# A change to a kernel

A Trainium2 kernel in raw Bass. Each change is traced through the code before it is run; then its result is given, and at the end why.

## The inputs

From the reference program:

~~~python
D_MODEL = 1024
BATCH = 1
SEQ = 256
DEPTH = 1
DEC_BATCH = 8
DEC_SEQ = 4
PAST_LEN = 2048
PAGE_SIZE = 128
D_MIX = D_MODEL
D_RET = D_MIX // 2
D_MOBA = D_MIX - D_RET
RET_HEADS = 4
RET_DK = D_RET // RET_HEADS
RET_DV = D_RET // RET_HEADS
RET_CHUNK = 128
MOBA_HEADS = 8
MOBA_HD = D_MOBA // MOBA_HEADS
MOBA_BLOCK = 256
MOBA_TOPK = 3
MOBA_Q_BLOCK = 64
N_EXPERTS = 32
TOP_K = 4
D_FF = D_MODEL
SWIGLU_LIMIT = 7.0
SWIGLU_ALPHA = 1.702
ROPE_BASE = 10000.0
EPS = 1e-5
D_IN = 4 * D_RET + 3 * D_MOBA
SPLIT_POINTS = (D_RET, 2 * D_RET, 3 * D_RET, 4 * D_RET, 4 * D_RET + D_MOBA, 4 * D_RET + 2 * D_MOBA)
NEG = -1e30
kernel_name = 'hymba_retention_moba_moe_step'
_drawn_inputs = setup_inputs
def setup_inputs(seed: int = 0) -> dict:
    key = jax.random.key(seed)
    ks = jax.random.split(key, 18)
    f32 = jnp.float32
    n_pages = PAST_LEN // PAGE_SIZE
    n_used = DEC_BATCH * n_pages
    n_phys = n_used + n_used // 4
    def nrm(k, shape, s):
        return jax.random.normal(k, shape, f32) * s
    return {
        'x_prompt': nrm(ks[0], (BATCH, SEQ, D_MODEL), 1.0),
        'x_sample': nrm(ks[1], (DEC_BATCH, DEC_SEQ, D_MODEL), 1.0),
        'cache_k': nrm(ks[2], (DEPTH, n_phys, PAGE_SIZE, MOBA_HEADS, MOBA_HD), 1.0),
        'cache_v': nrm(ks[3], (DEPTH, n_phys, PAGE_SIZE, MOBA_HEADS, MOBA_HD), 1.0),
        'state_ret': nrm(ks[4], (DEPTH, DEC_BATCH, RET_HEADS, RET_DK, RET_DV), 0.3),
        'page_table': jax.random.permutation(ks[5], n_phys)[:n_used].reshape(DEC_BATCH, n_pages).astype(jnp.int32),
        'norm1_g': 1.0 + nrm(ks[6], (DEPTH, D_MODEL), 0.02),
        'w_in': nrm(ks[7], (DEPTH, D_MODEL, D_IN), D_MODEL ** -0.5),
        'ret_norm_g': 1.0 + nrm(ks[8], (DEPTH, D_RET), 0.02),
        'w_out': nrm(ks[9], (DEPTH, D_MIX, D_MODEL), D_MIX ** -0.5),
        'norm2_g': 1.0 + nrm(ks[10], (DEPTH, D_MODEL), 0.02),
        'router_w': nrm(ks[11], (DEPTH, D_MODEL, N_EXPERTS), D_MODEL ** -0.5),
        'router_b': nrm(ks[12], (DEPTH, N_EXPERTS), 0.01),
        'w_gate_up': nrm(ks[13], (DEPTH, N_EXPERTS, D_MODEL, 2 * D_FF), D_MODEL ** -0.5),
        'b_gate_up': nrm(ks[14], (DEPTH, N_EXPERTS, 2 * D_FF), 0.01),
        'w_down': nrm(ks[15], (DEPTH, N_EXPERTS, D_FF, D_MODEL), D_FF ** -0.5),
        'b_down': nrm(ks[16], (DEPTH, N_EXPERTS, D_MODEL), 0.01),
        'final_norm_g': 1.0 + nrm(ks[17], (D_MODEL,), 0.02),
    }
def setup_inputs(seed=0):
    import zlib
    import numpy as np
    out = dict(_drawn_inputs(seed))
    spreads = {}
    factors = {'b_gate_up': 8.0, 'b_down': 8.0, 'final_norm_g': 2.853}
    for name, (base, spread) in spreads.items():
        noise = np.random.default_rng([zlib.crc32(name.encode()), seed]).standard_normal(out[name].shape)
        drawn = base * np.exp(spread * noise) if base else spread * noise
        out[name] = __import__('jax').numpy.asarray(drawn.astype(out[name].dtype))
    for name, factor in factors.items():
        out[name] = (out[name] * factor).astype(out[name].dtype)
    return out
~~~

## The kernel

This version passes the check below. Parts that the changes do not touch are left out, as marked.

~~~python
from contextlib import ExitStack
import numpy as np
import concourse.bass as bass
from concourse import mybir
F32 = mybir.dt.float32
I32 = mybir.dt.int32
U32 = mybir.dt.uint32
ALU = mybir.AluOpType
ACT = mybir.ActivationFunctionType
AXX = mybir.AxisListType.X
P = 128
D = 1024
KC = D // P
LP = 256
NS = 32
SEQS = 8
PAGES = 16
TILES = 3
# ... lines 19 to 45 left out
def shape_constants():
# ... lines 47 to 88 left out
    put("seq_mask", (seq[:, None] == np.arange(SEQS)[None]) * 1.0)
# ... lines 90 to 98 left out
    table, at = {"late": (first_late, 0)}, 0
# ... lines 100 to 106 left out
    def bank(self):
        return self.banks[self.n % 2]
# ... lines 109 to 126 left out
def build_kernel(nc, t, table, outs):
    with ExitStack() as ctx:
        def sem(name):
            return ctx.enter_context(nc.semaphore(name))
        ncols = table["late"][0]
        late_cols = sum(c for _, c in table.values()) - ncols
        WORDS = 53176
        arena = ctx.enter_context(nc.sbuf_tensor("arena", [P, WORDS], F32))
        psum = ctx.enter_context(nc.psum_tensor("psum", [P, 8, 512], F32))
        def at(start, *dims):
            flat = arena[:, start:start + int(np.prod(dims))]
            if len(dims) == 1:
                return flat
            names = "abcd"[:len(dims)]
            return flat.rearrange(f"p ({' '.join(names)}) -> p {' '.join(names)}",
                                  **dict(zip(names, dims)))
        gate_slot = [at(WSLOT * place, 2, F2) for place in PLACE]
        down_slot = [at(WSLOT * place, 4, D) for place in PLACE]
        win = at(0, 3, KC, 512)
        state = at(12288, SEQS, RH, P)
        DN = 16384
        kt_sb = at(DN, 2, 4 * 512)
        x_sb = at(DN + 4096, TILES, D)
        s_prompt = at(DN, 24, P)
        pt_prompt = at(12288, 24, P)
        rq_t = at(DN, RH, TOK)
        rk_t = at(DN + 1152, RH, TOK)
        z_rg = at(DN + 3072, TILES, 512)
        turn_2 = at(DN + 4608, TILES, RH, 64)
        z_rv = at(DN + 5376, TILES, 512)
        q_dec = at(DN + 6912, 2, RH, P)
        KV = DN + 8192
# ... lines 159 to 165 left out
        gain = at(cur, 28); cur += 28
        gain_in = at(cur, P); cur += P
        stat = at(cur, 64); cur += 64
# ... lines 169 to 171 left out
        page_all = at(cur, SEQS * PAGES).bitcast(I32)
        v_rows = at(cur, SEQS, PAGES // 2).bitcast(U32); cur += SEQS * PAGES
# ... lines 174 to 179 left out
        h_t = at(HT, KC, TOK)
        Z = cur; cur += 4608
# ... lines 182 to 186 left out
        mv_s = at(cur, 512); cur += 512
        SR = cur; cur += 4096
        s_raw = at(SR, 2, PAGES * P)
        Q = cur; cur += 3328
        mq_t = at(Q, 4, TOK)
        mk_t = at(Q + 1152, 4, TOK)
        qk = at(Q + 2304, 2, 16, NS)
        MX = cur; cur += 2304
        mix_t = at(MX, KC, TOK)
        gain2_in = at(SR + 256, 256)
        q_own = at(MX + D, 2, 4, NS)
        k_rows = at(MX + D + 256, 2 * PAGES).bitcast(U32)
# ... lines 199 to 205 stand in the diff
        out_s0, out_s1 = mv_s, pt_sb[:, 0, :]
        assert cur <= WORDS, cur
        tmp = at(Q, TILES, RH, P)
        sc_p = at(Q + 1536, 2, RH, P)
        st1 = at(Q + 2560, RH, P)
        sc_s = at(Q + 3072, RH, NS)
        qdm = at(HT, RH, SEQS, 36)
# ... lines 213 to 219 stand in the diff
        hn = at(Z, TILES, D)
        out2 = at(Z + 3072, D)
        y_quarters = at(Z + 4096, 256)
        gain_quarters = at(SR + 2048, 256)
        same_row = at(SR + 2304, P)
        xt = at(HT, KC, P)
        g_sb = at(HT + 1024, 512)
        l_sb = at(HT + 1536, 512)
        sg_sb = at(PT, 512)
        a_sb = at(PT + 512, 512)
        at_sb = mv_s.rearrange("p (q t) -> p q t", q=4)
# ... lines 231 to 241 left out
        y_out = hn
# ... lines 243 to 254 left out
        before = at(Q + 1114, 2, 64)
# ... lines 256 to 267 left out
        rw = at(C0 + table["cos"][0], KC, E)
        rb = at(C0 + table["cos"][0] + KC * E, E)
        assert (KC + 1) * E <= table["cos"][1] + table["sin"][1]
        bgu = at(C0 + table["cos"][0] + (KC + 1) * E, 2, 512)
        assert table["cos"][0] + (KC + 1) * E + 1024 <= table["valid"][0]
        x_p = t["x_prompt"][0].rearrange("(t p) d -> p t d", p=P)
        x_s = t["x_sample"].rearrange("s i d -> (s i) d")
        w_in = t["w_in"][0].rearrange("(k p) e -> p k e", p=P)
        w_out = t["w_out"][0].rearrange("(k p) e -> p k e", p=P)
# ... lines 277 to 280 left out
        n_phys = cv.shape[0] // 64
        BLOCKS = [4, 5, 6, 0, 1, 2, 3]
        SLOT = [0, 1, 2, 0, 1, 2, 0]
        late_in, st2_stored = sem("late_in"), sem("st2_stored")
        consts_in, tables_in, gains_in, pages_in, router_in = map(sem, (
            "consts_in", "tables_in", "gains_in", "pages_in", "router_in"))
        x_in = [sem(f"x_in{i}") for i in range(TILES)]
        win_in = [sem(f"win_in{i}") for i in range(3)]
        v_in = [sem(f"v_in{i}") for i in range(3)]
        k_in = [sem(f"k_in{i}") for i in range(4)]
        v_rows_ready = sem("v_rows_ready")
# ... lines 292 to 298 stand in the diff
        x_rms, x_rstd, x_scaled = map(sem, ("x_rms", "x_rstd", "x_scaled"))
        own_full, own_ready = sem("own_full"), sem("own_ready")
        s_evac = sem("s_evac")
        soft_bias, probs_ready, own_probs = map(sem, ("soft_bias", "probs_ready", "own_probs"))
        v_used, o_norm = sem("v_used"), sem("o_norm")
        p_bias, p_exp, p_probs = map(sem, ("p_bias", "p_exp", "p_probs"))
        mvs_ready, mk_stored, mv_stored = map(sem, ("mvs_ready", "mk_stored", "mv_stored"))
        rot_done, kdec_ready, qdec_ready, vblk_ready = map(sem, (
            "rot_done", "kdec_ready", "qdec_ready", "vblk_ready"))
        state_new, state_stored, st2_ready = map(sem, ("state_new", "state_stored", "st2_ready"))
        sig_ready, var_ready, std_ready, ret_ready = map(sem, (
            "sig_ready", "var_ready", "std_ready", "ret_ready"))
        wo_full, y_zero, y_ready, y_std, y_rstd, hn_ready = map(sem, (
            "wo_full", "y_zero", "y_ready", "y_std", "y_rstd", "hn_ready"))
        lg_full, d4_ready, e4_ready, gates_ready, rank_full = map(sem, (
            "lg_full", "d4_ready", "e4_ready", "gates_ready", "rank_full"))
        gt_full, rank_ready, moe_zero = map(sem, ("gt_full", "rank_ready", "moe_zero"))
        over_ready, work_ready = sem("over_ready"), sem("work_ready")
        wt_in = [sem(f"wt_in{i}") for i in range(RING)]
        w_used, u_read, esel_ready, hn_copied, quarters_ready = map(sem, (
            "w_used", "u_read", "esel_ready", "hn_copied", "quarters_ready"))
        glu_ready, sigm_ready, a_ready, at_full, at_ready, out_ready = map(sem, (
            "glu_ready", "sigm_ready", "a_ready", "at_full", "at_ready", "out_ready"))
        comb_full, comb_added, sgt_full, sgt_ready = map(sem, (
            "comb_full", "comb_added", "sgt_full", "sgt_ready"))
        lin_ready, selg_eq, qdm_zero = sem("lin_ready"), sem("selg_eq"), sem("qdm_zero")
        sel_ready, selg_ready, xt_full, xt_ready = map(sem, (
            "sel_ready", "selg_ready", "xt_full", "xt_ready"))
        picked_ready = sem("picked_ready")
        sq_ready, f_rstd, yo_ready, stored = map(sem, ("sq_ready", "f_rstd", "yo_ready", "stored"))
        y_placed, out_half, half_in, final_full, sq_quarters = map(sem, (
            "y_placed", "out_half", "half_in", "final_full", "sq_quarters"))
        mark = {}
# ... lines 332 to 343 left out
        def _(pe):
            A = Ring((0, 1), a_full, a_empty)
            V = Ring((2, 3), d_full, d_empty)
            mm, tr = nc.tensor.matmul, nc.tensor.transpose
            def transposes(ring, blocks, rows=P):
                ring.wait_empty(pe)
                b = ring.bank()
                col = 0
                for src in blocks:
                    m = src.shape[1]
                    last = tr(psum[0:m, b, col:col + rows], src, ident[0:rows, 0:rows])
                    col += rows
                return ring.filled(last)
# ... lines 357 to 360 left out
            def stay_awake(bank, times):
                for _ in range(times):
                    mm(psum[:, bank, :].rearrange("p (a b) -> p a b", a=4), ident,
                       ident.unsqueeze(1).broadcast_to([P, 4, P]), start=True, stop=True)
            pe.wait_ge(consts_in, 16)
            stay_awake(5, 2)
# ... lines 367 to 372 left out
            for tile in range(2):
                stay_awake(5, 2)
# ... lines 375 to 377 left out
            stay_awake(5, 2)
            pe.wait_ge(x_scaled, 1)
            n_x = transposes(A, [x_sb[0:NS, 2, k * P:(k + 1) * P] for k in range(KC)], NS)
            pe.wait_ge(a_empty, n_x)
            pe.wait_ge(d_empty, V.n)
            def sample_part(b):
# ... lines 384 to 386 left out
                for k in range(KC):
                    for j in range(4):
                        last = mm(psum[NS * j:NS * (j + 1), A.bank(), 0:P],
                                  h_t[:, k, LP:TOK], w[:, k, j * P:(j + 1) * P],
                                  start=k == 0, stop=k == KC - 1)
# ... lines 392 to 407 left out
            def prompt_part(b, tile):
# ... lines 409 to 414 left out
                for k in range(KC):
                    last = mm(psum[:, bank, :], h_t[:, k, tile * P:(tile + 1) * P],
                              w[:, k, :], start=k == 0, stop=k == KC - 1)
                    if k == KC - 1:
                        n = A.filled(last)
                    for u in range(first + units * k // KC, first + units * (k + 1) // KC):
# ... lines 421 to 426 left out
            stay_awake(5, 2)
# ... lines 428 to 435 left out
            mark["z1"] = [(a_empty, mk)]
            pe.wait_ge(a_empty, mq)
            slot_transposes(0)
            prompt_part(2, 0)
            pe.wait_ge(a_empty, mk)
# ... lines 441 to 443 left out
            pe.wait_ge(a_empty, mkt[2])
# ... lines 445 to 451 left out
            mark["z2"] = [(a_empty, mv)]
# ... lines 453 to 456 left out
            mark["z3"] = [(a_empty, n_rq)]
# ... lines 458 to 461 left out
            mark["z4"] = [(a_empty, n_rk)]
            def p_transposes(v):
# ... lines 464 to 467 left out
                mark[f"pt{v}"] = (a_full, n)
                return n
            def own_transposes(g):
                pe.wait_ge(own_probs, g + 1)
                V.wait_empty(pe)
                tr(psum[0:NS, V.bank(), 0:P], own_s[:, g, :], ident)
                pe.wait_ge(o_recip, g + 1)
                for s in range(4):
                    last = mm(psum[NS * s:NS * (s + 1), V.bank(), P:P + 1], ident[:, s::4], sm[:, g, 50:51],
                              start=True, stop=True)
                return V.filled(last)
            def values(v, n_pt, n_own=None):
                g, q = v // 4, v % 4
                pe.wait_ge(a_empty, n_pt)
                if q == 0:
                    pe.wait_ge(s_evac, 8)
                    pe.wait_ge(d_empty, n_own)
                    pe.wait_ge(mvs_ready, 1)
                    for s in range(4):
                        mm(psum[NS * s:NS * (s + 1), 6 + g, :], pt_own[0:NS, g, s::4],
                           mv_s[0:NS, :], start=True, stop=False, skip_group_check=True)
                for x in range(2):
                    n = 2 * v + x
                    pe.wait_ge(v_in[n % 3], 64 * (n // 3 + 1))
                    for r in range(2):
                        for s in range(4):
                            j = 2 * x + r
                            last = mm(psum[NS * s:NS * (s + 1), 6 + g, :],
                                      pt_sb[:, v % 2, j * P + s:(j + 1) * P:4],
                                      v_raw(n)[:, s, 512 * r:512 * (r + 1)], start=False,
                                      stop=q == 3 and j == 3, skip_group_check=True)
                    last.then_inc(v_used, 1)
            def o_transposes(g):
                pe.wait_ge(o_norm, g + 1)
                n = transposes(V, [o_sb[g][:, c * P:(c + 1) * P] for c in range(4)])
                mark[f"o_t{g}"] = (d_full, n)
# ... lines 504 to 507 left out
            mark["z5"] = [(a_empty, n_rv)]
            pt = p_transposes(0)
            po = own_transposes(0)
# ... lines 511 to 520 left out
            values(0, pt, po)
            prompt_part(6, 0)
            pt = p_transposes(1)
            values(1, pt)
# ... lines 525 to 527 left out
            mark["z6"] = [(a_empty, n_rg)]
            pt = p_transposes(2)
            values(2, pt)
# ... lines 531 to 534 left out
            pe.wait_ge(a_empty, A.n)
            pe.wait_ge(d_empty, V.n)
            pe.wait_ge(a_empty, mv)
# ... lines 538 to 561 left out
            rt.append((A, transposes(A, [q_dec[:, 0, c, :] for c in range(4)])))
            rt.append((V, transposes(V, [q_dec[0:NS, 1, c, :] for c in range(4)], NS)))
            mark["ret_t"] = [(A.full, A.n), (V.full, V.n)]
            pt = p_transposes(3)
            values(3, pt)
            evacuated(rt)
            sc = []
            for tile in range(3):
                w = COLS[tile]
                lo = tile * P
                V.wait_empty(pe)
                for h in range(RH):
# ... lines 574 to 579 stand in the diff
                ring.wait_empty(pe)
                for h in range(RH):
                    last = mm(psum[:, ring.bank(), h * P:(h + 1) * P], k_dec[:, tile, h, :],
                              z_rv[:, tile, h * P:(h + 1) * P], start=True, stop=True)
                n = ring.filled(last)
                if tile == 0:
# ... lines 586 to 596 stand in the diff
                              win[:, (7 + half) % 3, k, :], start=k == 4, stop=k == 3,
                              skip_group_check=True)
                return last
            def output_sample(half):
                A.wait_empty(pe)
                for k in range(KC):
                    for j in range(4):
                        last = mm(psum[NS * j:NS * (j + 1), A.bank(), 0:P], mix_t[:, k, LP:TOK],
                                  win[:, (7 + half) % 3, k, j * P:(j + 1) * P],
                                  start=k == 0, stop=k == KC - 1)
                mark[f"w_out_s{half}"] = (a_empty, A.filled(last))
            def retention_output(tile):
# ... lines 609 to 616 left out
                mark["ret_out"] = (a_empty, A.filled(last))
            def sample_retention_output():
                A.wait_empty(pe)
                o = [psum[NS * h:NS * (h + 1), A.bank(), 0:P] for h in range(RH)]
                for h in range(RH):
                    mm(o[h], sc_s[0:NS, h, :], z_rv[0:NS, 2, h * P:(h + 1) * P],
                       start=True, stop=False, skip_group_check=True)
                for s in range(SEQS):
                    for h in range(RH):
                        last = mm(o[h], qdm_flat[:, h, NS * s:NS * (s + 1)], state[:, s, h, :],
                                  start=False, stop=s == SEQS - 1, skip_group_check=True)
                A.filled(last)
# ... lines 629 to 634 stand in the diff
                    V.wait_empty(pe)
                    last = mm(psum[:, V.bank(), :], k_dec[0:NS, 2, h, :],
                              v_blk[0:NS, 4 * half:4 * half + 4, :], start=True, stop=True)
                    V.filled(last)
                mark[f"vblk{h}"] = (V.full, V.n)
            attention, retention = range(4, 8), range(4)
            pe.wait_ge(s_evac, 8)
            evacuated(prompt_mix)
            pe.wait_ge(win_in[1], 16 * 3)
            sample_state(0)
            pt = p_transposes(6)
            values(6, pt)
            sample_state(1)
            output_part(0, 0, 4, attention)
            pe.wait_ge(a_empty, n_st1)
# ... lines 650 to 652 left out
            output_part(1, 0, 5, attention)
# ... lines 654 to 656 left out
            output_part(0, 1, 6, attention)
            sample_state(3)
            pt = p_transposes(7)
            values(7, pt)
# ... lines 661 to 667 left out
            def logits(tile):
                w = COLS[tile]
                for k in range(KC):
                    last = mm(psum[0:w, LOGITS[tile], E * tile:E * (tile + 1)], h2_t[:, k, tile * P:tile * P + w],
                              rw[:, k, :], start=k == 0, stop=k == KC - 1)
                return last
            def norm_transposes(tile):
                for ring, k0 in ((A, 0), (V, 4)):
                    transposes(ring, [hn[:, tile, k * P:(k + 1) * P] for k in range(k0, k0 + 4)])
            evacuated(ret_mix[:1])
            output_part(0, 0, 4, retention).then_inc(wo_full, 1)
            output_part(0, 1, 6, retention).then_inc(wo_full, 1)
            pe.wait_ge(a_empty, A.n)
            pe.wait_ge(d_empty, V.n)
            output_sample(0)
# ... lines 683 to 703 stand in the diff
            pe.wait_ge(late_in, 16)
            def count(tile, lhs, src, **flags):
                return mm(psum[:, 5, E * tile:E * (tile + 1)], lhs, picked[:, src, :],
                          skip_group_check=True, **flags)
            pe.wait_ge(picked_ready, 2)
            count(0, earlier, 0, start=True, stop=True)
# ... lines 710 to 716 stand in the diff
            def gather(n, kk):
                pe.wait_ge(sel_ready, n + 1)
                for m in range(2):
                    for bank in range(2):
                        cols = slice(512 * bank + 256 * kk + m, 512 * bank + 256 * (kk + 1), 2)
                        o = psum[:, 6 + bank, P * (2 * kk + m):P * (2 * kk + m + 1)]
                        for tile in range(2):
                            mm(o, hn[:, tile, cols], sel[:, tile].rearrange("p a b -> p (a b)"),
                               start=tile == 0, stop=False, skip_group_check=True)
                    for bank in range(2):
                        cols = slice(512 * bank + 256 * kk + m, 512 * bank + 256 * (kk + 1), 2)
                        o = psum[:, 6 + bank, P * (2 * kk + m):P * (2 * kk + m + 1)]
                        rows = slice(NS * bank, NS * (bank + 1))
                        last = mm(o, hn[rows, 2, cols], sel[rows, 2].rearrange("p a b -> p (a b)"),
# ... lines 731 to 763 left out
            def combine_last(m):
# ... lines 765 to 779 left out
                mm(psum[:, 5, 0:1], same_row, stat[:, 52:53],
# ... lines 781 to 890 left out
            stay_awake(V.bank(), 1)
# ... lines 892 to 901 left out
            stay_awake(4, 2)
            pe.wait_ge(bias_in, 48)
# ... lines 904 to 930 left out
        def _(act):
            A = Ring((0, 1), a_full, a_empty)
# ... lines 933 to 947 left out
            def evacuate_scaled(dst, w, tile, chunks, gains):
                A.wait_full(act)
                for n, k in enumerate(chunks):
                    ins = copy(dst[:, k, tile * P:tile * P + w],
                               psum[:, A.bank(), n * w:(n + 1) * w], scale=gains[:, k:k + 1])
                A.emptied(ins)
# ... lines 954 to 960 left out
            def square(tile):
                r = COLS[tile]
                act.wait_ge(x_in[tile], 16)
                link(nc.scalar.activation(at(MX, D)[0:r], x_sb[0:r, tile, :], ACT.Square,
                                          accum_out=stat[0:r, tile:tile + 1]))
            def square_root(tiles):
                nc.scalar.activation(stat[:, 3 + tiles.start:3 + tiles.stop], stat[:, tiles], ACT.Sqrt,
# ... lines 968 to 971 left out
            copy(x_sb[0:NS, 2, :], x_sb[0:NS, 2, :], scale=stat[0:NS, 8:9]).then_inc(x_scaled, 1)
            act.wait_ge(d_empty, 1)
            evacuate_scaled(h_t, P, 0, range(4), gain)
            evacuate_scaled(h_t, P, 1, range(4), gain)
            evacuate_scaled(h_t, NS, 2, range(KC), gain)
# ... lines 977 to 981 left out
            def evacuate_block(dst, tile=0):
                A.wait_full(act)
                A.emptied(copy(dst[:, tile, :], psum[:, A.bank(), :], scale=stat[:, 6 + tile:7 + tile]))
# ... lines 985 to 1015 left out
            act.wait_ge(a_empty, A.n)
# ... lines 1017 to 1030 left out
            act.wait_ge(a_empty, A.n)
            copy(mv_s[0:NS, :], z[0:NS, 2, 2, :]).then_inc(mvs_ready, 1)
# ... lines 1033 to 1086 left out
            nc.scalar.activation(stat[:, 36:48], stat[:, 24:36], ACT.Sqrt, scale=1.0 / P,
                                 bias=const("eps")).then_inc(std_ready, 1)
            evacuate_pt(7)
            evacuate_scaled(mix_t, P, 0, range(4), gain[:, 16:20])
            evacuate_scaled(mix_t, NS, 2, range(4), gain[:, 16:20])
            def root(n, tile):
                act.wait_ge(y_ready, n + 1)
                link(nc.scalar.activation(hn[:, tile, :], y[:, tile, :], ACT.Square,
                                          accum_out=stat[:, 9 + tile:10 + tile]))
                nc.scalar.activation(stat[:, 12 + tile:13 + tile], stat[:, 9 + tile:10 + tile], ACT.Sqrt,
                                     scale=1.0 / D, bias=const("eps")).then_inc(y_std, 1)
            def scaled(n, tile):
                act.wait_ge(y_rstd, n + 1)
                copy(hn[:, tile, :], y[:, tile, :], scale=stat[:, 15 + tile:16 + tile])\
                    .then_inc(hn_ready, 1)
            root(0, 0)
            evacuate_sample(out_s0[0:NS, :])
            evacuate_sample(out_s1[0:NS, :])
            scaled(0, 0)
# ... lines 1106 to 1115 stand in the diff
            act.wait_ge(d4_ready, 1)
            nc.scalar.activation(top_w, top_w, ACT.Exp).then_inc(e4_ready, 1)
            def gathered(n):
                act.wait_ge(xt_full, n + 1)
                for k in range(KC):
                    ins = copy(xt[:, k, :], psum[:, 6 + k // 4, P * (k % 4):P * (k % 4 + 1)],
                               scale=gain[:, 20 + 4 * (k % 2) + k // 2:21 + 4 * (k % 2) + k // 2])
                ins.then_inc(xt_ready, 1)
            def pair(n, ahead):
                for e in range(2):
                    act.wait_ge(glu_ready, n * 2 + (e + 1))
                    nc.scalar.activation(sg_sb, g_sb, ACT.Sigmoid, scale=ALPHA).then_inc(sigm_ready, 1)
# ... lines 1128 to 1139 left out
            def last_pair(n):
# ... lines 1141 to 1148 left out
                nc.scalar.activation(stat[:, 63:64], stat[:, 9:10], ACT.Sqrt, scale=1.0 / D, bias=const("eps"))
# ... lines 1150 to 1165 left out
            def root_last(tile, total):
                nc.scalar.activation(stat[:, 53 + tile:54 + tile], total, ACT.Sqrt,
                                     scale=1.0 / D, bias=const("eps")).then_inc(sq_ready, 1)
            act.wait_ge(final_full, 1)
            nc.scalar.activation(squares[:, 0:256], psum[:, 0, 0:256], ACT.Square,
                                 accum_out=stat[:, 52:53]).then_inc(sq_quarters, 1)
            act.wait_ge(final_full, 2)
            root_last(2, psum[:, 5, 0:1])
            for tile in range(2):
                act.wait_ge(final_full, 3 + tile)
                link(nc.scalar.activation(squares.rearrange("p (a b) -> p a b", a=2), token_sum(tile), ACT.Square,
                                          accum_out=stat[:, 50 + tile:51 + tile]))
                root_last(tile, stat[:, 50 + tile:51 + tile])
        @block.vector
        def _(dve):
            V = Ring((2, 3), d_full, d_empty)
# ... lines 1182 to 1195 left out
            def evacuate_scaled(dst, w, tile, chunks, gains):
                V.wait_full(dve)
                for n, k in enumerate(chunks):
                    ins = v.tensor_scalar(dst[:, k, tile * P:tile * P + w],
                                          psum[:, V.bank(), n * w:(n + 1) * w],
                                          gains[:, k:k + 1], None, ALU.mult)
                V.emptied(ins)
# ... lines 1203 to 1207 left out
            evacuate(gain, width=28)
            dve.wait_ge(pages_in, 16)
            for s in range(4):
                part = slice(32 * s, 32 * (s + 1))
                ins = v.tensor_scalar(k_rows[part].rearrange("p (g n) -> p g n", g=2),
                                      page_all[part].rearrange("p (g s n) -> p s g n", g=2, s=4)[:, s],
                                      32.0, const("lane")[part, 0:1], ALU.mult, ALU.add)
            ins.then_inc(k_rows_ready, 1)
            dve.wait_ge(x_rms, 1)
            v.reciprocal(stat[:, 8:9], stat[:, 5:6]).then_inc(x_rstd, 1)
            dve.wait_ge(d_empty, 1)
            evacuate_scaled(h_t, P, 0, range(4, 8), gain)
            evacuate_scaled(h_t, P, 1, range(4, 8), gain)
            dve.wait_ge(x_rms, 2)
            v.reciprocal(stat[:, 6:8], stat[:, 3:5]).then_inc(x_rstd, 1)
# ... lines 1223 to 1237 left out
            for j in range(2):
                part = slice(64 * j, 64 * (j + 1))
                ins = v.tensor_scalar(v_rows_new[part], page_all[part].rearrange("p (s m two) -> p s m two", s=SEQS, two=2)
                                      [:, :, :, j], 64.0, const("lane")[part, 1:2], ALU.mult, ALU.add)
# ... lines 1242 to 1251 left out
            def choose(g):
# ... lines 1253 to 1263 left out
                link(v.tensor_tensor(eq, eq, const("before8").rearrange("p (j i) -> p j i", j=8), ALU.mult))
                link(v.tensor_tensor(gt, gt, eq, ALU.add))
                link(v.reduce_sum(w[:, 16:24], gt, axis=AXX))
                link(v.tensor_scalar(bias, w[:, 16:24], 2.5, NEG, ALU.is_gt, ALU.mult))
# ... lines 1268 to 1271 left out
                link(v.tensor_scalar(w[:, 32:33], w[:, 33:34], -SCALE, None, ALU.mult))
                v.tensor_scalar(bias, bias, w[:, 32:33], None, ALU.add).then_inc(soft_bias, 1)
            def normalise(g):
                dve.wait_ge(v_used, 8 * (g + 1))
                v.tensor_scalar(o_sb[g], psum[:, 6 + g, :], sm[:, g, 51:52], None, ALU.mult).then_inc(o_norm, 1)
# ... lines 1277 to 1290 left out
            def evacuate_own(g):
                w = sm[:, g, :]
                V.wait_full(dve)
                v.tensor_copy(w[:, 51:52], psum[:, V.bank(), P:P + 1])
                V.emptied(v.tensor_copy(pt_own[0:NS, g, :], psum[0:NS, V.bank(), 0:P]))
# ... lines 1296 to 1305 left out
            def rotate(w, waits):
# ... lines 1307 to 1309 left out
                v.tensor_tensor(turn_1, x1, sin, ALU.mult)
                link(v.tensor_tensor(turn_2, x2, sin, ALU.mult))
                v.tensor_tensor(x1, x1, cos, ALU.mult)
                link(v.tensor_tensor(x2, x2, cos, ALU.mult))
# ... lines 1314 to 1318 left out
            evacuate_own(0)
# ... lines 1320 to 1334 left out
            dve.wait_ge(d_empty, n)
            v.reduce_max(pm[:, 0:8], s_prompt[:, 0:8, :], axis=AXX)
            link(v.reduce_max(pm[:, 8:16], s_prompt[:, 8:24, :].rearrange("p (h b) t -> p h (b t)", h=8), axis=AXX))
            v.tensor_scalar(pm[:, 16:32], pm[:, 0:16], -SCALE, None, ALU.mult).then_inc(p_bias, 1)
# ... lines 1339 to 1341 left out
            v.tensor_tensor(q_dec, rot_q[:, 1:3], qd[:, 1:3].unsqueeze(3).broadcast_to([P, 2, RH, P]),
                            ALU.mult).then_inc(qdec_ready, 1)
            dve.wait_ge(p_exp, 1)
            link(v.reciprocal(pm[:, 48:64], pm[:, 32:48]))
            v.tensor_tensor(s_prompt[:, 0:8, :], s_prompt[:, 0:8, :],
                            pm[:, 48:56].unsqueeze(2).broadcast_to([P, 8, P]), ALU.mult)
            s1 = s_prompt[:, 8:24, :].rearrange("p (h b) t -> p h (b t)", h=8)
            v.tensor_tensor(s1, s1, pm[:, 56:64].unsqueeze(2).broadcast_to([P, 8, LP]), ALU.mult)\
# ... lines 1350 to 1361 left out
            v.tensor_tensor(k_dec, rot_k, kd.unsqueeze(3).broadcast_to([P, TILES, RH, P]),
                            ALU.mult).then_inc(kdec_ready, 1)
            evacuate_t(rq_t, 1)
            evacuate_t(rk_t, 1)
            evacuate_t(rk_t, 2)
            dve.wait_ge(qdm_zero, 1)
            V.wait_full(dve)
            V.emptied(v.tensor_copy(
                qdm[:, :, :, 0:4],
                psum[:, V.bank(), 0:P].rearrange("p (h s i) -> p h s i", h=RH, s=SEQS)))
            for tile in range(2):
                V.wait_full(dve)
                V.emptied(v.tensor_tensor(sc_p[:, tile].rearrange("p h t -> p (h t)"), psum[:, V.bank(), :],
                                          const("decay"), ALU.mult))
# ... lines 1376 to 1381 stand in the diff
                ins = v.scalar_tensor_tensor(st2[:, h, :], st1[:, h, :], GAMMA[h] ** P,
# ... lines 1383 to 1389 stand in the diff
                for half in range(2):
                    V.wait_full(dve)
                    s = state[:, 4 * half:4 * half + 4, h, :]
                    V.emptied(v.scalar_tensor_tensor(
                        s, s, GAMMA[h] ** 4, psum[:, V.bank(), :].rearrange("p (s d) -> p s d", s=4),
                        ALU.mult, ALU.add))
            dve.wait_ge(state_in, 16)
            new_states(0)
            new_states(1)
            ro, tm = (w.rearrange("p t h d -> p (t h) d") for w in (ret_o, tmp))
            dve.wait_ge(*mark["ret_out"])
            red = pm[:, 0:12]
            link(v.reduce_sum(red, ro, axis=AXX))
            link(v.tensor_scalar(red, red, 1.0 / P, None, ALU.mult))
            link(v.tensor_tensor(ro, ro, red.unsqueeze(2).broadcast_to([P, 12, P]), ALU.subtract))
            link(v.tensor_tensor(tm, ro, ro, ALU.mult))
            link(v.reduce_sum(stat[:, 24:36], tm, axis=AXX))
# ... lines 1407 to 1409 left out
            zg = z_rg.rearrange("p t (h d) -> p (t h) d", h=RH)
            sg = sig_g.rearrange("p t h d -> p (t h) d")
            link(v.tensor_tensor(sg, sg, zg, ALU.mult))
            link(v.tensor_tensor(ro, ro, sg, ALU.mult))
            dve.wait_ge(std_ready, 1)
            link(v.reciprocal(red, stat[:, 36:48]))
            v.tensor_tensor(tm, ro, red.unsqueeze(2).broadcast_to([P, 12, P]), ALU.mult)\
                .then_inc(ret_ready, 1)
            new_states(3)
            dve.wait_ge(d_empty, V.n)
            dve.sem_inc(state_new, 1)
# ... lines 1421 to 1427 stand in the diff
                v.reciprocal(stat[:, 15 + tile:16 + tile], stat[:, 12 + tile:13 + tile]).then_inc(y_rstd, 1)
            dve.wait_ge(wo_full, 1)
            v.tensor_tensor(y[:, 0, lo], psum[:, 4, :], y[:, 0, lo], ALU.add)
# ... lines 1431 to 1436 stand in the diff
            v.tensor_tensor(y[0:NS, 2, hi], out_s1[0:NS, :], y[0:NS, 2, hi], ALU.add).then_inc(y_ready, 1)
            inverse(1, 2)
# ... lines 1439 to 1448 stand in the diff
                wide = [P, TILES, 2, SLOTS]
                r = rankm[:, :, bass.ds(first, 2)].unsqueeze(3).broadcast_to(wide)
                i = slots.unsqueeze(1).unsqueeze(1).broadcast_to(wide)
                if not gated:
                    v.tensor_tensor(dst, i, r, ALU.is_equal).then_inc(sel_ready, 1)
                    return
                v.tensor_tensor(dst, i, r, ALU.is_equal).then_inc(selg_eq, 1)
                dve.wait_ge(selg_eq, n + 1)
                w = gates[:, :, bass.ds(first, 2)].unsqueeze(3).broadcast_to(wide)
                v.tensor_tensor(dst, dst, w, ALU.mult).then_inc(selg_ready, 1)
            dve.wait_ge(moe_zero, 1)
            dve.wait_ge(router_in, 32)
            dve.wait_ge(late_in, 16)
            for tile in (0, 2, 1):
                w = COLS[tile]
                dve.wait_ge(lg_full, 2 if tile == 1 else 1)
# ... lines 1465 to 1472 left out
                if tile == 2:
                    link(ins)
                    ins = v.tensor_scalar(picked[:, tile, :], picked[:, tile, :],
                                          const("valid")[:, 2:3], None, ALU.mult)
# ... lines 1477 to 1480 left out
            link(v.tensor_scalar(picked_off, picked, -BIG, BIG, ALU.mult, ALU.add))
# ... lines 1482 to 1494 left out
            link(v.reduce_sum(stat[:, 56:59], top_w, axis=AXX))
            link(v.reciprocal(stat[:, 59:62], stat[:, 56:59]))
            link(v.tensor_tensor(top_w, top_w, stat[:, 59:62].unsqueeze(2).broadcast_to([P, TILES, 4]), ALU.mult))
            link(v.tensor_tensor(hotw12, hot12,
                                 top_w.rearrange("p t k -> p (t k)").unsqueeze(2).broadcast_to([P, 12, E]),
                                 ALU.mult))
            link(v.reduce_sum(gates[:, :, 0:E], hotw.rearrange("p t k e -> p t e k"), axis=AXX))
            v.tensor_tensor(gates[:, :, 0:E], gates[:, :, 0:E], valid, ALU.mult).then_inc(gates_ready, 1)
# ... lines 1503 to 1514 left out
            def pair(n, ahead, gates_of_both_first=False):
                for e in range(2):
# ... lines 1517 to 1526 left out
                    v.scalar_tensor_tensor(l_sb, l_sb, 1.0, g_sb, ALU.add, ALU.mult)\
# ... lines 1528 to 1530 left out
                    v.tensor_tensor(a_sb, l_sb, sg_sb, ALU.mult).then_inc(a_ready, 1)
# ... lines 1532 to 1571 left out
            dve.wait_ge(fg_in, 16)
# ... lines 1573 to 1577 left out
            with dve.If(more > 0):
# ... lines 1579 to 1591 left out
                for m, what in enumerate((pair_of[0:1, :], r1)):
# ... lines 1593 to 1595 left out
                    link(v.tensor_tensor(w1, w1, f1.unsqueeze(1).broadcast_to([1, EXTRA, 64]), ALU.mult))
                    link(v.tensor_tensor(w1, w1, what.unsqueeze(1).broadcast_to([1, EXTRA, 64]), ALU.mult))
# ... lines 1598 to 1614 left out
            def final_norm(n, tile, dst, src, gains):
                dve.wait_ge(sq_ready, n + 1)
                r = stat[:, 53 + tile:54 + tile]
                v.reciprocal(r, r).then_inc(f_rstd, 1)
                dve.wait_ge(f_rstd, n + 1)
                v.scalar_tensor_tensor(dst, src, r, gains, ALU.mult, ALU.mult).then_inc(yo_ready, 1)
# ... lines 1621 to 1625 left out
        def _(pool):
# ... lines 1627 to 1632 left out
            link(g_.memset(stat, 0.0))
# ... lines 1634 to 1657 left out
            def v_block(h):
                if h:
                    pool.wait_ge(*mark[f"vblk{h - 1}"])
                g_.tensor_tensor(v_blk[0:NS],
                                 z_rv[0:NS, 2, h * P:(h + 1) * P].unsqueeze(1).broadcast_to([NS, SEQS, P]),
                                 const("seq_mask")[0:NS].unsqueeze(2).broadcast_to([NS, SEQS, P]),
                                 ALU.mult).then_inc(vblk_ready, 1)
            pool.wait_ge(v_rows_ready, 1)
            for n in range(8):
                v_set(n)
            pool.wait_ge(*mark["block6"])
            link(g_.memset(qdm_flat.rearrange("p a b -> p (a b)"), 0.0))
            pool.sem_inc(qdm_zero, 1)
            for n in range(8, 12):
                v_set(n)
# ... lines 1673 to 1678 stand in the diff
            v_block(1)
            v_set(14)
            v_set(15)
            v_block(2)
            v_block(3)
            pool.wait_ge(st2_ready, 1)
            pool.dma_start(outs[4][0, 0].rearrange("h k v -> k h v"), st2).then_inc(st2_stored, 16)
            pool.wait_ge(state_new, 1)
            pool.dma_start(outs[7][0].rearrange("s h k v -> k (s h) v"),
                           state.rearrange("p s h v -> p (s h) v")).then_inc(state_stored, 16)
            pool.wait_ge(*mark["pt7"])
# ... lines 1690 to 1695 left out
            pool.wait_ge(*mark["w_out"])
# ... lines 1697 to 1701 left out
        def _(sp):
            head = table["lane"][0] + 2
            sp.dma_start(consts[:, 0:head], t["shape_consts"][:, 0:head]).then_inc(consts_in, 16)
            sp.dma_start(x_sb[0:NS, 2, :], x_s).then_inc(x_in[2], 16)
            sp.dma_start(x_sb[:, 0, :], x_p[:, 0, :]).then_inc(x_in[0], 16)
# ... lines 1707 to 1711 left out
            sp.dma_start(x_sb[:, 1, :], x_p[:, 1, :]).then_inc(x_in[1], 16)
            def load_block(b):
                if b >= 3:
                    sp.wait_ge(*mark[f"block{b - 3}"])
                src = w_in[:, :, 512 * BLOCKS[b]:512 * (BLOCKS[b] + 1)] if b < 7 else \
                    w_out[:, :, 512 * (b - 7):512 * (b - 6)]
# ... lines 1718 to 1738 left out
            sp.dma_start(state.rearrange("p s h v -> p (s h) v"),
                         t["state_ret"][0].rearrange("s h k v -> k (s h) v")).then_inc(state_in, 16)
            def load_part(e, part, slot):
                if part < 4:
                    src = w_gu[e] if isinstance(e, int) else w_gu[bass.ds(e, 1)].rearrange("a d f -> (a d) f")
                    src, dst = src[256 * part:256 * (part + 1), :], gate_slot[slot]
                else:
                    src = w_dn[e] if isinstance(e, int) else w_dn[bass.ds(e, 1)].rearrange("a d f -> (a d) f")
                    src, dst = src[512 * (part - 4):512 * (part - 3), :], down_slot[slot]
                sp.dma_start(dst, src.rearrange("(p m) n -> p m n", p=P)).then_inc(wt_in[slot], 16)
            def load_turn(t):
                load_part(t // PARTS, t % PARTS, t % RING)
            sp.wait_ge(kdec_ready, 1)
# ... lines 1752 to 1763 stand in the diff
            sp.wait_ge(v_used, V_SETS)
            load_turn(2)
            sp.wait_ge(st2_ready, 1)
            sp.dma_start(late, t["shape_consts"][:, ncols:ncols + late_cols]).then_inc(late_in, 16)
            sp.wait_ge(ret_ready, 1)
            sp.wait_ge(*mark["vblk3"])
            load_turn(3)
            load_turn(4)
            sp.wait_ge(state_stored, 16)
            for b in range(2):
                sp.dma_start(bgu[E * b:E * (b + 1)],
                             t["b_gate_up"][0].rearrange("e (g b c) -> b e g c", g=2, b=2)[b]).then_inc(bias_in, 16)
            load_turn(5)
            sp.wait_ge(moe_zero, 1)
            sp.dma_start(out2[0:E, :], t["b_down"][0]).then_inc(bias_in, 16)
            sp.wait_ge(*mark["w_out"])
# ... lines 1780 to 1821 left out
_INS = ["x_prompt", "x_sample", "cache_k", "cache_v", "state_ret", "page_table", "norm1_g", "w_in",
        "ret_norm_g", "w_out", "norm2_g", "router_w", "router_b", "w_gate_up", "b_gate_up",
# ... lines 1824 to 1839 left out
~~~

## The check

Each version is built for the chip and then run in the instruction-level simulator with its race detector on. The run must end, and the outputs must be finite and agree with the reference within bounds. A version can fail by a data race, a semaphore race, a deadlock, NaN or inf, wrong values, a read of memory that it has not written, or a refusal by the build. The simulator fills memory that was never written with NaN and refuses most reads of bytes that still belong to an earlier tile. The race detector takes semaphore waits and drains, with what follows from them, as order. Queue order serves between TensorE's matmuls and transposes, except in the row-tile case below; on another engine it does not order a compute instruction's write after an earlier compute instruction's read, whatever the distance. It also counts as data races, when nothing orders them, two engines on one PSUM bank and 32-partition quadrant, reads included; two matmuls from different row tiles of one tiling mode into one bank and quadrant; and two Pool instructions in which different Q7 cores both read or both write the same 16 partitions, the cores being counted from each operand's start partition. A wait on an engine's compute instruction covers its earlier compute instructions. Most reads of SBUF or PSUM bytes last written under another tensor's name are refused, padding included.

## Change 1, to the kernel above

~~~diff
--- before.py
+++ after.py
@@ -199,7 +199,7 @@
         v_rows_new = at(MX + D + 288, SEQS, PAGES // 2).bitcast(U32)
         turn_1 = at(MX, TILES, RH, 64)
         q_t32 = at(SR, P)
-        o_sb = (at(SR + 1024, 512), mv_s)
+        o_sb = (at(DN + 1024, 512), mv_s)
         PT = cur; cur += 1024
         pt_sb = at(PT, 2, 512)
         pt_own = at(DN + 7936, 2, P)
@@ -213,7 +213,7 @@
         qdm_flat = at(HT, RH, 288)
         qd_t = at(HT + 1152, RH, P)
         st2 = at(HT + 1664, RH, P)
-        v_blk = at(SR, SEQS, P)
+        v_blk = at(DN, SEQS, P)
         y = at(SR, TILES, D)
         f_gain = at(SR + 3072, D)
         h2_t = at(HT, KC, TOK)
@@ -292,7 +292,7 @@
         k_rows_ready, k_trans, k_scored = map(sem, ("k_rows_ready", "k_trans", "k_scored"))
         qt_ready, qk_zero, qk_ready, q_own_ready, o_recip = map(sem, (
             "qt_ready", "qk_zero", "qk_ready", "q_own_ready", "o_recip"))
-        state_in, y_in, fg_in, bias_in = map(sem, ("state_in", "y_in", "fg_in", "bias_in"))
+        state_in, y_in, y_s_in, fg_in, bias_in = map(sem, ("state_in", "y_in", "y_s_in", "fg_in", "bias_in"))
         a_full, a_empty, d_full, d_empty = map(sem, ("a_full", "a_empty", "d_full", "d_empty"))
         act_step, dve_step, pool_step = map(sem, ("act_step", "dve_step", "pool_step"))
         zeroed = sem("zeroed")
@@ -574,6 +574,8 @@
                     last = mm(psum[0:w, V.bank(), h * w:(h + 1) * w], rk_t[:, h, lo:lo + w],
                               rq_t[:, h, lo:lo + w], start=True, stop=True)
                 sc.append(V.filled(last))
+            mark["sc"] = (d_full, sc[2])
+            po = own_transposes(1)
             pe.wait_ge(kdec_ready, 1)
             pe.wait_ge(a_empty, n_rv)
             for tile, ring in ((0, A), (1, V)):
@@ -586,11 +588,9 @@
                     n_st1 = n
                     mark["st1"] = (a_empty, n)
             pt = p_transposes(4)
-            po = own_transposes(1)
             values(4, pt, po)
             o_transposes(0)
             pt = p_transposes(5)
-            values(5, pt)
             def output_part(tile, half, bank, chunks):
                 for k in chunks:
                     last = mm(psum[:, bank, :], mix_t[:, k, tile * P:(tile + 1) * P],
@@ -629,6 +629,7 @@
             pe.wait_ge(d_empty, sc[2])
             pe.wait_ge(state_in, 16)
             sample_retention_output()
+            values(5, pt)
             def sample_state(h):
                 pe.wait_ge(vblk_ready, h + 1)
                 for half in range(2):
@@ -683,21 +684,22 @@
             output_sample(1)
             output_part(1, 0, 5, retention).then_inc(wo_full, 1)
             output_part(1, 1, 7, attention)
+            output_part(1, 1, 7, retention).then_inc(wo_full, 1)
+            mark["w_out"] = (wo_full, 4)
             pe.wait_ge(hn_ready, 1)
             norm_transposes(0)
+            n_0 = (A.n, V.n)
             pe.wait_ge(hn_ready, 2)
-            transposes(A, [hn[0:NS, 2, k * P:(k + 1) * P] for k in range(KC)], NS)
-            output_part(1, 1, 7, retention).then_inc(wo_full, 1)
-            mark["w_out"] = (wo_full, 4)
-            pe.wait_ge(a_empty, A.n)
-            pe.wait_ge(d_empty, V.n)
+            n_2 = transposes(A, [hn[0:NS, 2, k * P:(k + 1) * P] for k in range(KC)], NS)
+            pe.wait_ge(a_empty, n_0[0])
+            pe.wait_ge(d_empty, n_0[1])
             pe.wait_ge(router_in, 32)
             logits(0)
-            logits(2).then_inc(lg_full, 1)
-            stay_awake(V.bank(), 1)
             pe.wait_ge(hn_ready, 3)
             norm_transposes(1)
-            stay_awake(A.bank(), 1)
+            pe.wait_ge(a_empty, n_2)
+            logits(2).then_inc(lg_full, 1)
+            stay_awake(7, 1)
             pe.wait_ge(a_empty, A.n)
             pe.wait_ge(d_empty, V.n)
             logits(1).then_inc(lg_full, 1)
@@ -710,7 +712,6 @@
             count(1, ones, 0, start=False, stop=False)
             count(2, ones, 0, start=False, stop=False)
             count(2, earlier, 2, start=False, stop=False)
-            stay_awake(V.bank(), 1)
             pe.wait_ge(picked_ready, 3)
             count(1, earlier, 1, start=False, stop=True)
             count(2, ones, 1, start=False, stop=True).then_inc(rank_full, 1)
@@ -1106,10 +1107,9 @@
             root(1, 2)
             scaled(1, 2)
             act.wait_ge(st2_stored, 16)
+            root(2, 1)
             evacuate_scaled(h2_t, P, 0, range(4), gain[:, 8:16])
             evacuate_scaled(h2_t, NS, 2, range(KC), gain[:, 8:16])
-            root(2, 1)
-            scaled(2, 1)
             evacuate_scaled(h2_t, P, 1, range(4), gain[:, 8:16])
             act.wait_ge(hn_ready, 2)
             copy(hn[NS:2 * NS, 2, :], hn[0:NS, 2, :]).then_inc(hn_copied, 1)
@@ -1376,6 +1376,7 @@
             V.wait_full(dve)
             V.emptied(v.tensor_tensor(sc_s[0:NS].rearrange("p h t -> p (h t)"), psum[0:NS, V.bank(), 0:P],
                                       const("decay_s")[0:NS], ALU.mult))
+            evacuate_own(1)
             V.wait_full(dve)
             dve.wait_ge(*mark["st1"])
             for h in range(RH):
@@ -1383,7 +1384,6 @@
                                              psum[:, V.bank(), h * P:(h + 1) * P], ALU.mult, ALU.add)
             dve.wait_ge(d_empty, V.emptied(ins))
             dve.sem_inc(st2_ready, 1)
-            evacuate_own(1)
             normalise(0)
             heads_to_mix(0)
             def new_states(h):
@@ -1421,7 +1421,7 @@
             normalise(1)
             evacuate_scaled(mix_t, P, 1, range(4), gain[:, 16:20])
             heads_to_mix(1)
-            dve.wait_ge(y_in, 32)
+            dve.wait_ge(y_in, 16)
             lo, hi = slice(0, 512), slice(512, D)
             def inverse(n, tile):
                 dve.wait_ge(y_std, n + 1)
@@ -1431,6 +1431,7 @@
             dve.wait_ge(wo_full, 2)
             v.tensor_tensor(y[:, 0, hi], psum[:, 6, :], y[:, 0, hi], ALU.add).then_inc(y_ready, 1)
             inverse(0, 0)
+            dve.wait_ge(y_s_in, 16)
             dve.wait_ge(*mark["w_out_s0"])
             v.tensor_tensor(y[0:NS, 2, lo], out_s0[0:NS, :], y[0:NS, 2, lo], ALU.add)
             dve.wait_ge(*mark["w_out_s1"])
@@ -1439,10 +1440,12 @@
             dve.wait_ge(wo_full, 3)
             v.tensor_tensor(y[:, 1, lo], psum[:, 5, :], y[:, 1, lo], ALU.add)
             dve.wait_ge(st2_stored, 16)
-            evacuate_scaled(h2_t, P, 0, range(4, 8), gain[:, 8:16])
             dve.wait_ge(wo_full, 4)
             v.tensor_tensor(y[:, 1, hi], psum[:, 7, :], y[:, 1, hi], ALU.add).then_inc(y_ready, 1)
+            evacuate_scaled(h2_t, P, 0, range(4, 8), gain[:, 8:16])
             inverse(2, 1)
+            dve.wait_ge(y_rstd, 3)
+            v.tensor_scalar(hn[:, 1, :], y[:, 1, :], stat[:, 16:17], None, ALU.mult).then_inc(hn_ready, 1)
             evacuate_scaled(h2_t, P, 1, range(4, 8), gain[:, 8:16])
             def one_hot(n, slots, first, gated):
                 dst = selg if gated else sel
@@ -1673,6 +1676,7 @@
             pool.wait_ge(tables_in, 16)
             pool.wait_ge(*mark["pt3"])
             wait_all(pool, mark["z5"])
+            pool.wait_ge(*mark["sc"])
             v_block(0)
             v_set(12)
             v_set(13)
@@ -1752,12 +1756,13 @@
             sp.dma_start(rw, t["router_w"][0].rearrange("(k p) e -> p k e", p=P)).then_inc(router_in, 16)
             sp.dma_start(rb, t["router_b"][0:1].partition_broadcast(P).rearrange("p a e -> p (a e)"))\
                 .then_inc(router_in, 16)
+            sp.wait_ge(*mark["pt3"])
+            sp.dma_start(y[:, 0:2, :], x_p).then_inc(y_in, 16)
             sp.wait_ge(v_used, V_SETS - 2)
             load_turn(0)
             sp.wait_ge(*mark["pt7"])
             sp.wait_ge(y_zero, 1)
-            sp.dma_start(y[:, 0:2, :], x_p).then_inc(y_in, 16)
-            sp.dma_start(y[0:NS, 2, :], x_s).then_inc(y_in, 16)
+            sp.dma_start(y[0:NS, 2, :], x_s).then_inc(y_s_in, 16)
             sp.dma_start(f_gain, t["final_norm_g"].partition_broadcast(P)).then_inc(fg_in, 16)
             sp.wait_ge(v_used, V_SETS - 1)
             load_turn(1)
~~~

### Trace

1. Hunks in order.
- `o_sb[0]` moves from SR+1024 to DN+1024 (512 words).
- `v_blk` moves from SR to DN (8×128 = 1024 words).
- New semaphore `y_s_in`.
- PE: `mark["sc"] = (d_full, sc[2])`; `own_transposes(1)` moves ahead of the state products.
- PE: `values(5, pt)` moves behind `sample_retention_output()`.
- PE tail: `output_part(1, 1, 7, retention)` moves before the hn transposes; `logits(2)` moves after `norm_transposes(1)`; `stay_awake` calls change, one now on bank 7.
- One `stay_awake(V.bank(), 1)` among the counts goes.
- ACT: `root(2, 1)` moves up, `scaled(2, 1)` goes.
- DVE: `evacuate_own(1)` moves before the st2 loop; `y_in` 32 becomes 16; `y_s_in` wait added; the h2_t evacuation moves; DVE writes `hn[:, 1, :]`.
- Pool: `pool.wait_ge(*mark["sc"])` before `v_block(0)`.
- SP: `y[:, 0:2, :]` is loaded after `mark["pt3"]`, on `y_in`; y's sample rows on `y_s_in`.

2. `v_blk` at DN..DN+1023. Aliases of it or of `o_sb[0]`: `rq_t` = DN, RH×TOK = 4×288 = 1152 words; `rk_t` = DN+1152..DN+2303; `s_prompt` = DN..DN+3071; `kt_sb` is older. Is the last read of `rq_t` before Pool's write? The readers are the score matmuls over three tiles, the last filling `sc[2]`, and possibly a read in elided lines. `mark["sc"]` is (d_full, sc[2]), and PE matmuls finish in order, so all score reads are done. The reader of `qd_t`/`qdm` for the sample is separate; `retention_output` (lines 609 to 616 left out) may read `qd_t` at HT+1152, a scaled copy. Its own writer is left out; it would read `rq_t` on some engine.

3. `qd_t` is [RH, P], probably filled by transposes of `q_dec[:, 0]` ("ret_t"), not from `rq_t`; `rt` has `q_dec[:, 0, c, :]` transposed. That closes it as far as print shows: rq_t's only shown readers are the scores.

4. `s_prompt` readers are p transposes or normalisation before the rq_t evacuation; rq_t already overwrites it in passing order, so `v_blk`, ordered after the scores that read rq_t, is after them.

5. `o_sb[0]` at DN+1024..DN+1535 overlaps rq_t words 1024 to 1151 and rk_t words 0 to 383. `normalise(0)` on DVE waits `dve.wait_ge(v_used, 8 * (g + 1))` = 8, for sets 0 to 7 by values(0..3). Values(3) precedes the scores on PE, so v_used does not cover them. But DVE has done `V.wait_full(dve)` for the scores of all tiles, sc_s included, before; sc_s evacuation follows d_full reaching sc[2]. So the reads of rq_t and rk_t are done. DVE's own writes there (`evacuate_t(rq_t, 1)`, `evacuate_t(rk_t, 1)`, `evacuate_t(rk_t, 2)`) precede; the other writes of rq_t and rk_t are ACT's, and PE waited on them (`evacuated(rt)`). Own DVE write after write at the same words: evacuate_t wrote, d_empty was incremented, PE waited and filled, DVE waited: ordered.
`v_blk` ends at DN+1023, o_sb[0] starts at DN+1024: no overlap.

6. The `y` load. `y = at(SR, TILES, D)`; `y[:, 0:2, :]` is SR..SR+2047. Occupants of SR: `s_raw` (2×2048 = SR..SR+4095), `q_t32` SR..127, `gain2_in` SR+256, formerly v_blk and o_sb[0]. SP waits `mark["pt3"]` = (a_full, n) for p_transposes(3). These are PE transposes of the softmax probabilities. What do they read? p_transposes lines 464 to 467 are left out; `s_raw` has [2, PAGES*P], two groups g of 2048 words, and v runs 0..7 with g = v // 4. So p_transposes(0..3) read `s_raw[:, 0, :]`, 4×512 columns, and 4..7 read `s_raw[:, 1, :]`. After pt3, group 0, SR..SR+2047, is free, and y[:, 0:2] covers exactly those words. The previous v_blk write by Pool was also after mark pt3, which agrees with group 0.
PT transposes complete implies reads complete.
Are other readers of group 0 left? The softmax's own reads preceded probs. `y_zero` covers something previously: SP still waits on it for the sample rows. Is y_zero a zeroing of y's padding `y[NS:, 2, :]`? By name a memset of tile 2's rows after pt7 (Pool lines 1690 to 1695, left out). If it zeroes the whole of y, it would wipe tiles 0 and 1; the diff leaves that untouched and it is after `mark["pt7"]`. The name with "y[0:NS, 2]" suggests only tile 2 would need it, since tiles 0 and 1 get every row by DMA. The line is left out; no guess.

7. Who wrote gain2_in at SR+256? Lines left out; it is early (transposed to gain). It sits inside s_raw's first group, which is written later, so it closes.
`gain_quarters` at SR+2048 and `same_row` SR+2304 are later.

8. Old DVE users of `y_in`: `dve.wait_ge(y_in, 16)` now covers the one DMA with y_in, and y_s_in the sample one. Before, 32 with both. Each semaphore has one increment of 16: no ambiguity. Other readers, ACT's `root`, follow y_ready. SP issues pt3 wait after `rw`/`rb` loads and after kdec_ready; SP stuck waits? pt3's PE fill precedes everything here and does not depend on SP's later loads except v sets on Pool. Values(2) needs v_in from Pool sets 8–11's predecessors; fine.

9. PE/DVE V ring order. PE now: scores (3 V fills), own_transposes(1) (V), then state products tile 0 on A and tile 1 on V. DVE: two sc_p, sc_s, `evacuate_own(1)`, then st2's wait_full. Same order. `own_transposes(1)` waits `own_probs` 2 and o_recip 2, from ACT/DVE.Could ACT or DVE hold those two back until st1 is served? On DVE no `o_recip` increment stands between `evacuate_t(rq_t, 1)` and the old `evacuate_own(1)` except in the printed lines, which have none. It therefore lies before the score evacuations, and its inputs do too. ACT's `own_probs` line is left out; the reciprocal before the scores shows that group 1's sums exist early, which makes a cycle through ACT's st1 evacuation unlikely, without proving it.

10. `evacuate_own(1)` writes `pt_own` at DN+7936..DN+8191; `q_dec` ends at DN+6912+1024 = DN+7936. They meet without overlap. `values(4, pt, po)` still waits `d_empty` ≥ po.

11. `values(5)` moved. It uses sets 10 and 11 and `pt_sb[:, 1]`. `v_set(13)` reuses set 10's slot (13 % 3 = 1 = 10 % 3), so it waits for values(5), which itself waits only on sets 10 and 11, loaded before `v_block(0)`. `sample_retention_output` waits for `state_in`, loaded by SP before `kdec_ready`, and for nothing from `v_block`. `p_transposes(6)` still follows values(5), and `v_block(1)` waits for vblk0, issued by `sample_state(0)`, which needs only `v_block(0)`. There is no cycle.

12. Is a weight load landing on the new homes? Places are 4096 words apart by the shape [2, F2] and [4, D], so DN = 4×4096 begins a place; PLACE is left out. That place also holds z_rg from DN+3072, whose last reader precedes `ret_ready`, so the turn that fills it must follow `sp.wait_ge(ret_ready, 1)` and `sp.wait_ge(*mark["vblk3"])`. vblk3 is a d_full count, after the last v_blk read and after `o_transposes(0)` in PE order. Both new buffers are covered.

13. PE tail. Bank 7's group opens at k == 4 and closes at k == 3 with its last part, now directly after the attention part; mix_t's retention chunks of tile 1 were already consumed by `output_part(1, 0, 5, retention)`. wo_full reaches 4 before the hn waits, so ACT's early `root(2, 1)` (y_ready 3) depends on DVE's adds, which need only wo_full 4. DVE then reaches h2_t tile 0, whose V fill comes from hn_ready 1. No cycle.

14. `logits(0)` waits n_0: ACT's and DVE's tile-0 evacuations. `logits(2)` waits n_2, the ACT sample evacuation. A fills run tile 0, sample, tile 1; ACT empties in that order. `logits(1)` waits all.

15. `stay_awake(7, 1)` writes bank 7 with start. DVE's bank 7 read precedes `evacuate_scaled(h2_t, P, 0, range(4, 8), ...)`, whose d_empty PE has waited for through n_0[1]. Could it spoil logits in bank 7? LOGITS is left out. The old code wrote logits(0) and (2) while DVE might still read bank 7, so those are elsewhere; logits(1) comes after and starts its own group.

16. DVE's `hn[:, 1, :]` write: ACT used the same words as Square scratch in `root(2, 1)`. `inverse` waits y_std ≥ 3, which the later Sqrt raises. `stat[:, 16:17]` is settled by `dve.wait_ge(y_rstd, 3)`: inverse(0,0), (1,2), (2,1) give 3. hn_ready goes 1, 2 from ACT, then 3 from DVE only after y_std 3, behind both ACT increments. No different increment can meet ≥ 2. Operands are [P, 1024] with a [P, 1] scalar in SBUF, legal.

17. `mark["w_out"]` now fires before the hn transposes. SP's uses load over win, whose PE readers are all earlier. Pool's lines 1697 to 1701 are left out.

18. Weighing: every printed dependency closes. The riskiest access is the early y load over `s_raw[:, 0]`, closed by `sp.wait_ge(*mark["pt3"])`; what remains is the unseen extent of the memset behind `y_zero`, the unseen place of `own_probs`, and Pool's lines after `w_out`. A data race would be the first failure if the memset or Pool's lines misfit, a deadlock if the place of `own_probs` does; the forecast is a pass.

Verdict before the run: it passes the check (chance of passing: 77 in 100).

### Result

The version passed the check. It also gave the right result on a Trainium2 chip.

## Why change 1 passed

A near version failed with a data race:

~~~text
RaceCondition: Single-core race (core 0)
WRITE(arena) without proper synchronization with prior op WRITE(arena) that updates y_in to 16, but this WRITE only waited on y_in >= 0. The prior op is SDMA packets on HWDGE queue of SP (qSPDynamicHW) engines 0,1,2,3,4,5,6,7,8,9,10,11,12,13,14,15 (#25 on engine 0).
Prior Instruction I-4495 :  SP DMACopy wait:S[a_full]>=42 out=[dt.float32@arena_set+42370:[[53176, 128], [1024, 2], [1, 1024]]] in=[dt.float32@x_prompt_set:[[1024, 128], [131072, 2], [1, 1024]]] queue=qSPDynamicHW mode=Copy oob_is_err=True cce_op=AluOpType.bypass single_packet=False ant_dge_precooked=True  update:S[y_in]+=16
[cut]
~~~

From that version to this one:

~~~diff
--- before.py
+++ after.py
@@ -200,5 +200,5 @@
         turn_1 = at(MX, TILES, RH, 64)
         q_t32 = at(SR, P)
-        o_sb = (at(SR + 1024, 512), mv_s)
+        o_sb = (at(DN + 1024, 512), mv_s)
         PT = cur; cur += 1024
         pt_sb = at(PT, 2, 512)
~~~

The riskiest access is the early load `sp.dma_start(y[:, 0:2, :], x_p)`. Its own wait is now `mark["pt3"]`, behind SP's earlier `kdec_ready`; before the change SP had also passed `mark["pt7"]` and `y_zero`. It fills SR to SR+2047. By the printed shapes, p transposes 0 to 3 read that half of `s_raw`, and they are finished at pt3. Two later tenants had to leave.

`v_blk` goes to DN, guarded by `pool.wait_ge(*mark["sc"])`, after the scores have read `rq_t`. `o_sb[0]` goes to DN+1024, and `normalise(0)` writes it after DVE has waited for the three score fills.

The near version lacked only the `o_sb` move. Its message names the SP DMA that waits for `a_full` 42 and writes arena words from 42370, two rows of 1024: 42370 to 44417. Taking 42370 as SR, the old `o_sb[0]` is 43394 to 43905, inside. The unnamed second write is likely that of `normalise(0)`: it waits for `v_used`, never for `y_in`. The rule, from the message: an SP DMA's write and a compute instruction's write of the same bytes need a semaphore order.

Before the change the same address was safe: `o_transposes(0)` precedes pt7 on PE, and the load waited for pt7.

The trace in hindsight. The forecast was right. Steps 2, 5 and 6 decided it: the freed half of `s_raw` equals the span of `y[:, 0:2, :]`, and both evicted buffers land after the last score read. The trace did not say that leaving `o_sb[0]` in place would have raced with the load.

Step 13 is false in "which need only wo_full 4": before the third `y_ready` DVE also passes `dve.wait_ge(st2_stored, 16)` and `inverse(1, 2)`. Step 11 has the same fault twice: `values(5, pt)` also waits for `a_empty` at `pt`, and before `sample_state(0)` PE also waits for `s_evac` and `win_in[1]`, and inside it for an empty V bank. None of these closes a cycle. Steps 2, 3, 6, 7, 9, 12, 15 and 17, among others, rested partly on left-out lines or a guess. The pass settles, for the simulator, the doubts over `y_zero`, `own_probs` and Pool's lines after `w_out`.

To carry over. When a load into reused memory is issued earlier, list every buffer that shares its span and is written after the new wait, and check that each has moved or is ordered with the load.
